# A change to a kernel

A Trainium2 kernel in raw Bass. Each change is traced through the code before it is run; then its result is given, and at the end why.

## The inputs

From the reference program:

~~~python
D_MODEL = 1024
BATCH = 1
SEQ = 512
DEPTH = 1
D_MIX = D_MODEL
D_PLE = 256
DA = D_MIX // 2
HA = 4
DA_V = DA // HA
DA_QK = DA_V // 2
DB = D_MIX - DA
HB = 16
DB_H = DB // HB
D_IN = 3 * DA + 3 * DB
GRID_W = 64
WIN_R = 8
WIN_C = 16
Q_COLS = 16
K_COLS = 32
ROPE_THETA = 10000.0
EPS = 1e-6
Q_BLOCK = 128
NEG = -1e30
N_GROUPS = 4
EXPERTS_PER_GROUP = 8
N_EXPERTS = N_GROUPS * EXPERTS_PER_GROUP
TOP_K = 2
D_EXPERT = 512
MOE_BLOCK = 128
DEPTH_2 = 2
CTX_LEN = 256
NORM_EPS = 1e-6
N_MIXERS = 2
GQA_HEADS = 16
GQA_KV_HEADS = 4
GQA_GROUP = GQA_HEADS // GQA_KV_HEADS
GQA_HEAD_DIM = 64
GQA_WIDTH = GQA_HEADS * GQA_HEAD_DIM
GQA_KV_WIDTH = GQA_KV_HEADS * GQA_HEAD_DIM
GQA_IN_COLS = 2 * GQA_KV_WIDTH + 2 * GQA_WIDTH
GQA_CTX_COLS = 2 * GQA_KV_WIDTH
MLA_HEADS = 16
MLA_NOPE = 64
MLA_ROPE = 32
MLA_V = 64
MLA_Q_LORA = 384
MLA_KV_LORA = 256
MLA_WIDTH = MLA_HEADS * MLA_V
MLA_CTX_COLS = MLA_KV_LORA + MLA_ROPE
MLA_IN_COLS = MLA_CTX_COLS + MLA_Q_LORA + MLA_WIDTH
def setup_inputs(seed=0):
    out = dict(first_inputs(seed))
    for name, value in second_inputs(seed + 1).items():
        if name != "x":
            out[name + "_2"] = value
    return out
def setup_inputs(seed=0):
    import zlib
    import numpy as np
    out = dict(_drawn_inputs(seed))
    spreads = {}
    factors = {'g_qa': 3.269,
     'g_ka': 3.58,
     'lam_k2': 8.0,
     'g_qb': 8.0,
     'g_kb': 8.0,
     'rpb': 2.919,
     'g_plg': 8.0,
     'g_ple': 6.802,
     'ctx_2': 7.205,
     'c_ctx_2': 2.834,
     'l0_b_mod_2': 8.0,
     'l0_norm_2': 8.0,
     'l0_q_norm_2': 8.0,
     'l0_k_norm_2': 8.0,
     'l1_b_mod_2': 8.0,
     'l1_norm_2': 8.0,
     'l1_kv_a_norm_2': 8.0,
     'l1_q_a_norm_2': 8.0,
     'l1_w_q_b_2': 4.831,
     'l1_q_norm_2': 8.0,
     'l1_k_nope_norm_2': 8.0,
     'l1_k_rope_norm_2': 8.0}
    for name, (base, spread) in spreads.items():
        noise = np.random.default_rng([zlib.crc32(name.encode()), seed]).standard_normal(out[name].shape)
        drawn = base * np.exp(spread * noise) if base else spread * noise
        out[name] = __import__('jax').numpy.asarray(drawn.astype(out[name].dtype))
    for name, factor in factors.items():
        out[name] = (out[name] * factor).astype(out[name].dtype)
    return out
~~~

## The kernel

This version passes the check below. Parts that the changes do not touch are left out, as marked.

~~~python
import math
from contextlib import ExitStack, contextmanager
import numpy as np
import concourse.bass as bass
import concourse.mybir as mybir
from concourse.alu_op_type import AluOpType as ALU
F32 = mybir.dt.float32
I32 = mybir.dt.int32
ACT = mybir.ActivationFunctionType
AX = mybir.AxisListType
ds = bass.ds
P = 128
D = 1024
DK = D // P
GRID_W, ROWS, CB = 64, 8, 16
SEQ, CTX = 512, 256
XT, CT = SEQ // P, CTX // P
AT = XT + CT
# ... lines 19 to 22 left out
N_GROUPS, PER_GROUP, D_EXPERT = 4, 8, 512
N_EXPERTS = N_GROUPS * PER_GROUP
CAP = 64
MAX_BLOCKS = 2 * SEQ // CAP + N_EXPERTS
# ... lines 27 to 61 left out
def constants():
# ... lines 63 to 67 left out
    fields = dict(
        ident=np.eye(P, dtype=np.float32),
        ones=np.ones((P, P), np.float32),
        before=np.triu(np.ones((P, P), np.float32), 1),
# ... lines 72 to 79 left out
        block_no=np.tile(np.arange(MAX_BLOCKS, dtype=np.float32), (P, 1)),
# ... lines 81 to 86 left out
def slot_ids():
    tok = np.arange(XT)[None, :] * P + np.arange(P)[:, None]
    out = np.zeros((P, 2, XT, 2), np.int32)
    for s in range(2):
        out[:, s, :, 0] = 2 * tok
        out[:, s, :, 1] = 2 * (s * SEQ + tok)
    return out.reshape(P, -1)
def half_ids():
    h = np.zeros((P, 2), np.int32)
    h[P // 2:] = 1
    return h
# ... lines 98 to 126 left out
def stage(nc, name, start=0, software_dma=(), **sems):
    made = {k: [nc.alloc_semaphore(f"{name}_{k}{'' if n is None else i}") for i in range(n or 1)]
            for k, n in sems.items()}
    every = [x for got in made.values() for x in got]
    if start:
        for k, got in made.items():
            for x in got:
                if k not in software_dma:
                    nc.gpsimd.sem_inc(x, start)
    with nc.Block() as block:
        yield block, {k: got if sems[k] else got[0] for k, got in made.items()}
    nc.clear_and_free_semaphores(every)
    nc.all_engine_barrier(sem_only=True)
class Chain:
    def __init__(self, eng, sem, base=0):
        self.eng, self.sem, self.base, self.n = eng, sem, base, 0
# ... lines 143 to 156 left out
    chain(dve.scalar_tensor_tensor(out=v, in0=root, scalar=0.5, in1=v, op0=ALU.mult, op1=ALU.add))
# ... lines 158 to 160 left out
def norm_transpose(nc, name, m, src, K, T, gain, shift, out, spill=None):
    W = K * P
# ... lines 163 to 165 left out
    with ExitStack() as c:
        sb = lambda n, s: c.enter_context(nc.sbuf_tensor(f"{name}_{n}", s, F32))
        squares, xn = sb("squares", [P, W]), sb("xn", [P, 2, W])
# ... lines 169 to 171 left out
        with stage(nc, name, start=1, act_chain=None, dve_chain=None, sd_done=2, rs_done=2, xn_done=2,
                   turned=2, out_done=2, spilled=2) as (block, s):
            @block.scalar
            def _(act):
                def body(i):
                    chain = Chain(act, s["act_chain"], 1 + 2 * i)
                    for p in range(2):
# ... lines 179 to 181 left out
                        act.activation(sd[:, p:p + 1], ss[:, p:p + 1], ACT.Sqrt, bias=m["eps"],
                                       scale=1.0 / W).then_inc(s["sd_done"][p], 1)
# ... lines 184 to 186 left out
            def _(dve):
                def body(i):
# ... lines 189 to 200 left out
                    for p in range(2):
# ... lines 202 to 207 left out
                        else:
                            chain(dve.tensor_tensor(o, v, of_tile(gain, t), ALU.mult))
                            dve.tensor_tensor(o, o, of_tile(shift, t), ALU.add).then_inc(s["out_done"][p], 1)
# ... lines 211 to 221 left out
            if spill is not None:
                @block.sync
                def _(sp):
                    def body(i):
                        for p in range(2):
                            sp.wait_ge(s["xn_done"][p], 1 + i + 1)
                            sp.dma_start(spill[ds(2 * i + p, 1)].rearrange("a p d -> p (a d)"), xn[:, p, :]).then_inc(s["spilled"][p], 16)
# ... lines 229 to 231 left out
def dense(nc, name, lhs, KT, T, w, n_chunks, width, emit, both=True, col0=0, links=0):
    pairs, NB, H = n_chunks // 2, 4, T // 2
    with ExitStack() as c:
        wb = c.enter_context(nc.sbuf_tensor(f"{name}_w", [P, 2, KT, width], F32))
        tmp = c.enter_context(nc.sbuf_tensor(f"{name}_tmp", [P, 2, width], F32))
        ps = c.enter_context(nc.psum_tensor(f"{name}_ps", [P, NB, 512], F32))
        with stage(nc, name, start=1, loaded=2, mm=NB, ev=NB, dve_chain=None, act_chain=None) as (block, s):
# ... lines 239 to 243 left out
            def _(sp):
                def load(i, cp):
                    sp.dma_start(wb[:, cp], src[:, :, ds(col0 + (2 * i + cp) * width, width)]).then_inc(s["loaded"][cp], 16)
# ... lines 247 to 274 left out
            def emptying(eng, is_act, sem):
                units = [u for u in range(2 * T) if not both or u % 2 == is_act]
                def body(i, cps):
                    chain = Chain(eng, sem, 1 + i * (len(units) * links))
                    for u in units:
# ... lines 280 to 282 left out
                        eng.wait_ge(s["mm"][b], 1 + i * H + u // NB + 1)
                        emit(eng, is_act, u % T, 2 * i + u // T, ps[:, b, 0:width], tmp[:, is_act], chain).then_inc(s["ev"][b], 1)
                        if links:
                            eng.wait_ge(s["ev"][b], 1 + i * H + u // NB + 1)
# ... lines 287 to 294 left out
def dense_t(nc, name, act_t, KT, tokens, w, col0, n_chunks, emit):
    pieces = [(a, min(512, tokens - a)) for a in range(0, tokens, 512)]
    NB, CW = 4, 512
    with ExitStack() as c:
        wb = c.enter_context(nc.sbuf_tensor(f"{name}_w", [P, 2, KT, CW], F32))
        ps = c.enter_context(nc.psum_tensor(f"{name}_ps", [P, NB, 512], F32))
        with stage(nc, name, start=1, loaded=2, mm=NB, ev=NB) as (block, s):
# ... lines 302 to 305 left out
            def _(sp):
                for cc in range(n_chunks):
# ... lines 308 to 310 left out
                    sp.dma_start(wb[:, cc % 2], src[:, :, col0 + cc * CW:col0 + (cc + 1) * CW]).then_inc(s["loaded"][cc % 2], 16)
# ... lines 312 to 326 left out
def head_norms(nc, name, m, T, jobs):
    J = len(jobs)
    with ExitStack() as c:
        sb = lambda n, s: c.enter_context(nc.sbuf_tensor(f"{name}_{n}", s, F32))
# ... lines 331 to 333 left out
        with stage(nc, name, start=1, squared=None, summed=None, rooted=None, scaled=None, turned=None, done=None, dve_chain=None) as (block, s):
            @block.scalar
            def _(act):
                def body(t):
# ... lines 338 to 340 left out
                    for j, (x, H, d, _, _) in enumerate(jobs):
                        act.wait_ge(s["summed"], 1 + t * J + j + 1)
                        act.wait_ge(s["scaled"], 1 + t * J)
                        act.activation(st[j][:, 1, :], st[j][:, 0, :], ACT.Sqrt, bias=m["eps"], scale=1.0 / d).then_inc(s["rooted"], 1)
                loop(act, T, body)
            @block.vector
            def _(dve):
                def body(t):
                    chain = Chain(dve, s["dve_chain"], 1 + t * (5 * J + sum(1 for q in jobs if q[4])))
                    for j in range(J):
                        dve.wait_ge(s["squared"], 1 + t * J + j + 1)
                        dve.wait_ge(s["rooted"], 1 + t * J)
                        dve.tensor_reduce(st[j][:, 0, :], sq[j][:], AX.X, ALU.add).then_inc(s["summed"], 1)
                    for j, (x, H, d, cos, rot) in enumerate(jobs):
                        dve.wait_ge(s["rooted"], 1 + t * J + j + 1)
                        chain(inverse_root(dve, chain, st[j][:, 0, :], st[j][:, 1, :], d, st[j][:, 3, :], st[j][:, 2, :]))
                        dve.tensor_tensor(x(t), x(t), st[j][:, 2, :].unsqueeze(2).to_broadcast([P, H, d]), ALU.mult).then_inc(s["scaled"], 1)
                    turns = 0
                    for j, (x, H, d, cos, rot) in enumerate(jobs):
# ... lines 360 to 364 left out
                        if rot:
# ... lines 366 to 368 left out
                            dve.tensor_tensor(xr, xr, tw[j][:], ALU.add).then_inc(s["done"], 1)
                        else:
                            dve.tensor_tensor(x(t), x(t), cc, ALU.mult).then_inc(s["done"], 1)
                loop(dve, T, body)
            @block.gpsimd
            def _(pool):
                def body(t):
                    for j, (x, H, d, cos, rot) in enumerate(jobs):
# ... lines 377 to 380 left out
                        pool.wait_ge(s["done"], 1 + t * J)
# ... lines 382 to 390 left out
def attention(nc, name, m, pairs, U, nh, dv, q_src, k_src, v_src, out, gate=None, split=False,
              stage_k=(True, True), combine=None, bias=None, tiles=XT, ktiles=XT):
    NU = len(U)
    R = split or P
    NS = nh if split else 1
    KT = ktiles
    heads = 1 if combine is not None else nh
    W = 1024 if KT > 4 else 512
# ... lines 399 to 401 left out
        cut = [list(range(lo, hi))] if n <= 3 and bias is not None else [list(range(lo, lo + (n + 1) // 2)), list(range(lo + (n + 1) // 2, hi))]
        pieces.append([x for x in cut])
    order = [(p, u, i) for p in range(2) for u in range(NU) for i in range(nh)]
# ... lines 405 to 410 left out
    with ExitStack() as c:
        sb = lambda n, s: c.enter_context(nc.sbuf_tensor(f"{name}_{n}", s, F32))
# ... lines 413 to 418 left out
        S = c.enter_context(nc.psum_tensor(f"{name}_S", [P, 4, 512], F32))
# ... lines 420 to 429 left out
        with stage(nc, name, start=1, staged=2, vstaged=2, zeroed=None, tq=None, tk=None, eq=None, ek=None, scored=4,
# ... lines 431 to 441 left out
            def _(pool):
                if not split:
                    pool.memset(kT[:], 0.0).then_inc(s["zeroed"], 1)
                def body(i):
# ... lines 446 to 460 left out
                    for p in range(2):
                        for u, (t, lo, hi) in enumerate(U):
                            b, before = par(p, u)
                            for x in range(nh):
# ... lines 465 to 468 left out
                                pool.tensor_tensor(w, w, rc[:, b, x:x + 1].to_broadcast([P, (hi - lo) * P]), ALU.mult).then_inc(s["weighted"][x], 1)
                loop(pool, pairs, body)
            @block.sync
            def _(sp):
# ... lines 473 to 484 left out
                def refill(i):
                    for p in range(2):
                        sp.wait_ge(s["tq"], 1 + 2 * i + p + 1)
                        sp.sem_inc(s["reload"], 1)
                        sp.wait_ge(s["tk"], 1 + sum(stage_k) * i + sum(stage_k[:p + 1]))
                        sp.sem_inc(s["reload"], 1)
                        for b in range(2):
                            sp.wait_ge(s["pv"][b], 1 + i * NU + sum(1 for y in range((p + 1) * NU) if y % 2 == b))
                            sp.sem_inc(s["reload"], 1)
                        if bias is not None:
                            sp.wait_ge(s["em_done"][p], 1 + i + 1)
                        sp.sem_inc(s["reload"], 1)
# ... lines 497 to 580 left out
            def empty_weights(eng, act, i, p, u, x):
                b, before = par(p, u)
                for n, kts in enumerate(pieces[u]):
# ... lines 584 to 586 left out
                    eng.wait_ge(s["turned"][bank], 1 + i * per_bank + use + 1)
                    eng.wait_ge(s["pv"][b], 1 + i * NU + before)
                    copy(nc, eng, act, pT[:, b, x, kts[0]:kts[-1] + 1, :],
                         Tp[:, bank, 0:len(kts) * P].rearrange("p (k q) -> p k q", q=P)).then_inc(s["emptied"][bank], 1)
            def highest(dve, i, p, u, x):
# ... lines 592 to 595 left out
                if bias is None:
                    dve.wait_ge(s["exped"][x], 1 + count(i, p, u))
                    dve.tensor_reduce(nm[:, b, x:x + 1], scores_of(x, lo, n), AX.X, ALU.max, negate=True).then_inc(s["maxed"][x], 1)
                else:
# ... lines 600 to 606 left out
                    dve.tensor_tensor(w, scores_of(x, 0, n).rearrange("p (d r k) -> p d r k", r=WIN_R, k=CB),
                                      EM[:, p, x, at:at + n], ALU.add).then_inc(s["maxed"][x], 1)
                    dve.wait_ge(s["maxed"][x], 1 + count(i, p, u) + 1)
                    dve.tensor_reduce(nm[:, b, x:x + 1], pr[:, b, x, 0:n * P], AX.X, ALU.max, negate=True).then_inc(s["lowered"][x], 1)
            def invert(dve, i, p, u, x, chain):
                b, before = par(p, u)
                dve.wait_ge(s["exped"][x], 1 + count(i, p, u) + 1)
                if combine is not None and x == 1:
                    chain(dve.reciprocal(rc[:, b, 1:2], sm[:, b, 1:2]))
                    dve.tensor_scalar(rc[:, b, 1:2], rc[:, b, 1:2], combine, None, ALU.mult).then_inc(s["inverted"][1], 1)
# ... lines 617 to 619 left out
            def _(dve):
                def body(i):
                    chain = Chain(dve, s["dve_chain"], 1 + i * 2 * NU)
                    for p in range(2):
# ... lines 624 to 633 left out
                        for u in range(NU):
                            if combine is not None:
# ... lines 636 to 639 left out
                                w0, w1 = pr[:, b, 0, 0:(hi - lo) * P], pr[:, b, 1, 0:(hi - lo) * P]
                                dve.scalar_tensor_tensor(out=w0, in0=w0, scalar=rc[:, b, 0:1], in1=w1, op0=ALU.mult,
                                                         op1=ALU.add).then_inc(s["weighted"][0], 1)
# ... lines 643 to 697 left out
def bias_table(nc, name, m, rpb, table):
# ... lines 699 to 701 left out
    with ExitStack() as c:
        pad = c.enter_context(nc.sbuf_tensor(f"{name}_pad", [P, 2, wide], F32))
        with stage(nc, name, zero=None, loaded=None, stored=None) as (block, s):
# ... lines 705 to 708 left out
            def _(sp):
# ... lines 710 to 712 left out
                for cc in range(CB):
                    sp.dma_start(table[cc].rearrange("(a h) (r c) -> (h r) a c", a=2, c=3 * CB),
                                 pad[0:q, :, CB - 1 - cc:CB - 1 - cc + 3 * CB]).then_inc(s["stored"], 16)
                sp.wait_ge(s["stored"], 16 * CB)
def scale_tables(nc, name, jobs):
    with stage(nc, name, chain=None) as (block, s):
# ... lines 719 to 734 left out
def modulation(nc, name, m, w, b_cols, b_gate, norm, gain, shift, gate, conds):
    NC = 3 * D // 512
    with ExitStack() as c:
        sb = lambda n, s: c.enter_context(nc.sbuf_tensor(f"{name}_{n}", s, F32))
        wb = sb("w", [P, 2, DK, 1024])
        sc = sb("silu", [P, DK, 2])
# ... lines 741 to 745 left out
        with stage(nc, name, loaded=2, silu=None, mm=None, zeroed=None, rows_done=None, turned=None,
# ... lines 747 to 749 left out
            def _(sp):
                sp.dma_start(bg[:], b_gate).then_inc(s["bg"], 16)
                for x in range(3):
                    if x == 2:
                        sp.wait_ge(s["mm"], 1)
                    sp.dma_start(wb[:, x % 2], src[:, :, x * 1024:(x + 1) * 1024]).then_inc(s["loaded"][x % 2], 16)
            @block.scalar
            def _(act):
                act.activation(sc[:], m["cond"].rearrange("p (k c) -> p k c", c=2), ACT.Silu).then_inc(s["silu"], 1)
            @block.tensor
            def _(pe):
                pe.wait_ge(s["silu"], 1)
# ... lines 762 to 779 left out
            def _(dve):
# ... lines 781 to 790 left out
                for t in range(AT):
                    x = 0 if t < XT else 1
                    for half in range(2):
# ... lines 794 to 797 left out
                        chain(dve.tensor_tensor(g, cols[:, :, 32 * (2 + half) + x], bb, ALU.add))
                        chain(dve.scalar_tensor_tensor(out=g, in0=g, scalar=1.0, in1=norm[:, half * 4:half * 4 + 4], op0=ALU.add, op1=ALU.mult))
                dve.wait_ge(s["spread"], 1)
                dve.wait_ge(s["bg"], 16)
                for j in range(2):
                    for x in range(conds):
                        chain(dve.tensor_tensor(gate[:, x, j * 512:(j + 1) * 512], pg[:, 2 * j + x, :], bg[:, j * 512:(j + 1) * 512], ALU.add))
def first_of(dve, chain, out, x, top, prio, best, n):
    shape = list(x.shape)
    chain(dve.tensor_tensor(out, x, top.unsqueeze(2).to_broadcast(shape), ALU.is_equal))
# ... lines 808 to 814 stand in the diff
        wr, L = sb("wr", [P, DK, NL]), sb("L", [P, XT, NL])
        top_g, best, sum_g = sb("top_g", [P, XT]), sb("best", [P, XT]), sb("sum_g", [P, XT])
        G, z = sb("G", [P, XT, N_GROUPS]), sb("z", [P, XT, N_GROUPS])
        picked = sb("picked", [P, XT, N_GROUPS, PER_GROUP])
        el = sb("el", [P, XT, PER_GROUP])
        E = sb("E", [P, 2, XT, PER_GROUP])
        top_e = sb("top_e", [P, 2, XT])
        ratio, wt = sb("ratio", [P, XT]), sb("wt", [P, 2, XT])
        O = sb("O", [P, 2, XT, N_GROUPS, PER_GROUP])
        A = sb("A", [P, XT, N_EXPERTS])
# ... lines 825 to 828 left out
        cnt, nb, upto, start, one = (sb(x, [P, N_EXPERTS]) for x in ("cnt", "nb", "upto", "start", "one"))
        cmp, be = sb("cmp", [P, MAX_BLOCKS, N_EXPERTS]), sb("be", [P, MAX_BLOCKS])
        pl = c.enter_context(nc.psum_tensor(f"{name}_pl", [P, XT, P], F32))
        pk = c.enter_context(nc.psum_tensor(f"{name}_pk", [P, 8, N_EXPERTS], F32))
        with stage(nc, name, loaded=None, logits=None, chosen=None, ranked=None, chain=None, low=None, exped=None,
                   init=None, table=None, put=None) as (block, s):
            @block.sync
            def _(sp):
                sp.dma_start(slots, slots_init).then_inc(s["init"], 16)
                sp.dma_start(wr[:], w_router.rearrange("(k p) n -> p k n", p=P)).then_inc(s["loaded"], 16)
                sp.dma_start(ids[:].rearrange("p a b c -> p (a b c)"), slot_ids_dram).then_inc(s["loaded"], 16)
# ... lines 840 to 859 left out
            def _(dve):
# ... lines 861 to 865 left out
                dve.tensor_tensor(z[:], LG, top_g[:].unsqueeze(2).to_broadcast([P, XT, N_GROUPS]), ALU.subtract).then_inc(s["low"], 1)
# ... lines 867 to 879 left out
                dve.tensor_tensor(A[:], flat(O[:, 0]), flat(O[:, 1]), ALU.add).then_inc(s["chosen"], 1)
# ... lines 881 to 896 left out
                chain(dve.tensor_tensor_scan(upto[:], one[:], nb[:], 0.0, ALU.mult, ALU.add))
                chain(dve.tensor_tensor(start[:], upto[:], nb[:], ALU.subtract))
                chain(dve.tensor_scalar(start[:], start[:], float(CAP), None, ALU.mult))
                chain(dve.tensor_tensor(pos[:], pk[:, 0:XT, :], start[:].unsqueeze(1).to_broadcast([P, XT, N_EXPERTS]), ALU.add))
                for x in range(2):
                    chain(dve.tensor_tensor(A[:], flat(O[:, x]), pos[:], ALU.mult))
                    chain(dve.tensor_reduce(dest[:, x], A[:], AX.X, ALU.add))
                chain(dve.tensor_copy(dest_i[:], dest[:]))
                chain(dve.tensor_tensor(cmp[:], upto[:].unsqueeze(1).to_broadcast([P, MAX_BLOCKS, N_EXPERTS]),
                                        m["block_no"].unsqueeze(2).to_broadcast([P, MAX_BLOCKS, N_EXPERTS]), ALU.is_le))
# ... lines 907 to 913 stand in the diff
                pool.wait_ge(s["table"], 1)
                for n in range(2 * XT):
# ... lines 916 to 1041 stand in the diff
        with stage(nc, name, loaded=2, chain=None) as (block, s):
            @block.sync
            def _(sp):
                for x in range(2):
                    sp.dma_start(y[:, x], ys[x * SEQ:(x + 1) * SEQ, :].rearrange("(t p) d -> p t d", p=P)).then_inc(s["loaded"][x], 16)
            @block.vector
            def _(dve):
                chain = Chain(dve, s["chain"])
# ... lines 1050 to 1052 left out
def load(nc, name, pairs):
    with stage(nc, name, sp_in=None, act_in=None) as (block, s):
        @block.sync
        def _(sp):
            for out, in_ in pairs[0::2]:
                sp.dma_start(out, in_).then_inc(s["sp_in"], 16)
            sp.wait_ge(s["sp_in"], 16 * len(pairs[0::2]))
        if len(pairs) > 1:
            @block.scalar
            def _(act):
                for out, in_ in pairs[1::2]:
                    act.dma_start(out, in_).then_inc(s["act_in"], 16)
                act.wait_ge(s["act_in"], 16 * len(pairs[1::2]))
def lambda_scalar(nc, name, m, neg_lam):
    with ExitStack() as c:
        prod = c.enter_context(nc.sbuf_tensor(f"{name}_prod", [P, 2, 64], F32))
        dots = c.enter_context(nc.sbuf_tensor(f"{name}_dots", [P, 2], F32))
        with stage(nc, name, chain=None, dots=None, exped=None) as (block, s):
            v = m["lam"].rearrange("p (a b d) -> p a b d", a=2, b=2)
            @block.vector
            def _(dve):
                chain = Chain(dve, s["chain"])
                chain(dve.tensor_tensor(prod[:], v[:, :, 0], v[:, :, 1], ALU.mult))
                dve.tensor_reduce(dots[:], prod[:], AX.X, ALU.add).then_inc(s["dots"], 1)
# ... lines 1077 to 1083 left out
def sub_norm(nc, name, m, o, heads):
    with ExitStack() as c:
        sb = lambda n, s: c.enter_context(nc.sbuf_tensor(f"{name}_{n}", s, F32))
# ... lines 1087 to 1089 left out
        with stage(nc, name, sq=None, summed=None, rooted=None, chain=None) as (block, s):
            @block.scalar
            def _(act):
                for h in range(heads):
                    act.activation(sq[:, h], o[:, h], ACT.Square).then_inc(s["sq"], 1)
                for h in range(heads):
                    act.wait_ge(s["summed"], h + 1)
                    act.activation(root[:, h], ps[:, h], ACT.Sqrt, bias=m["eps"], scale=1.0 / P).then_inc(s["rooted"], 1)
# ... lines 1098 to 1110 left out
def add_side(nc, name, m, g_ple, y, gate, h):
    with ExitStack() as c:
        sb = lambda n, s: c.enter_context(nc.sbuf_tensor(f"{name}_{n}", s, F32))
        sq, st, wide = sb("sq", [P, D]), sb("st", [P, 4, XT]), sb("g", [P, D])
        with stage(nc, name, chain=None, act_chain=None, rooted=None, loaded=None) as (block, s):
# ... lines 1116 to 1119 left out
            def _(act):
# ... lines 1121 to 1123 left out
                act.activation(st[:, 1], st[:, 0], ACT.Sqrt, bias=m["eps"], scale=1.0 / D).then_inc(s["rooted"], 1)
# ... lines 1125 to 1146 left out
def build(nc, A, prm_at, const_at, stop=None, dbg=None):
    with ExitStack() as top:
        def sb(c, name, shape, dt=F32):
            return c.enter_context(nc.sbuf_tensor(name, shape, dt))
        prm = sb(top, "params", [P, sum(n for _, n in prm_at.values())])
        cst = sb(top, "consts", [P, sum(n for _, n in const_at.values())])
        m = {k: prm[:, a:a + n] for k, (a, n) in prm_at.items()}
        m.update({k: cst[:, a:a + n] for k, (a, n) in const_at.items()})
        hx = sb(top, "residual", [P, AT, D])
# ... lines 1156 to 1162 stand in the diff
            if stop == key:
                load(nc, "dbg", [(dbg, ap)])
                return True
        load(nc, "load", [(prm[:], A["params"]), (cst[:], A["consts"]),
                          (hx[:, 0:XT], rows(A["x"])), (hx[:, XT:AT], rows(A["ctx"]))])
        if debug("load", hx[:, 0:XT]): return
        with ExitStack() as c:
            oT = sb(c, "mix_out", [P, DK, SEQ])
            with ExitStack() as cc:
                proj = sb(cc, "mix_proj", [P, XT, 3 * D])
                bias_table(nc, "rpb", m, A["rpb"], table)
                with ExitStack() as ca:
                    aT = sb(ca, "mix_in", [P, DK, SEQ])
# ... lines 1176 to 1201 left out
                attention(nc, "diff", m, 2, [(t, 0, XT) for t in range(XT)], 2, P, group(0), group(512), group(1024),
                          lambda i, p: oT[:, ds(2 * i + p, 1), :].rearrange("p a t -> p (a t)"), combine=neg_lam[:])
                sub_norm(nc, "subn", m, oT[:, 0:4], 4)
                if debug("diff", oT[:, 0:4]): return
                attention(nc, "near", m, 2, [(t, max(t - 1, 0), min(t + 2, XT)) for t in range(XT)], 4, NA_D,
                          group(1536), group(2048), group(2560),
                          lambda i, p: oT[:, ds(4 + 2 * i + p, 1), :].rearrange("p a t -> p (a t)"), bias=table)
                if debug("near", oT[:, 4:8]): return
# ... lines 1210 to 1222 stand in the diff
            side, sg = sb(c, "side", [P, XT, D]), sb(c, "side_gate", [P, XT, D])
            with ExitStack() as cc:
                pT = sb(cc, "side_in", [P, 2, SEQ])
                load(nc, "load_p", [(pT[:], A["p_t"].rearrange("(k p) t -> p k t", p=P))])
                dense(nc, "side_w", tokens_of(pT), 2, XT, A["w_ple"], 2, 512, store_to(nc, side, 512))
                aT = sb(cc, "plg_in", [P, DK, SEQ])
                norm_transpose(nc, "plg_norm", m, lambda t: hx[:, ds(t, 1), :].rearrange("p a d -> p (a d)"), DK, XT, m["g_plg"], None, aT)
                sg_raw = lambda eng, is_act, t, cidx, ps, tmp, chain: copy(nc, eng, is_act, sg[:, t, ds(cidx * 512, 512)], ps)
                dense(nc, "plg_w", tokens_of(aT), DK, XT, A["w_plg"], 2, 512, sg_raw)
            with stage(nc, "sigm", done=None) as (block, s):
                @block.scalar
                def _(act):
                    for t in range(XT):
                        act.activation(sg[:, t], sg[:, t], ACT.Sigmoid).then_inc(s["done"], 1)
            add_side(nc, "side_add", m, A["g_ple"], side, sg[:], hx)
        if debug("h3", hx[:, 0:XT]): return
        with ExitStack() as c:
# ... lines 1240 to 1242 left out
            with ExitStack() as cc:
                proj = sb(cc, "l0_proj", [P, AT, 1536])
                with ExitStack() as ca:
                    aT = sb(ca, "l0_in", [P, DK, AT * P])
# ... lines 1247 to 1270 left out
        with ExitStack() as c:
# ... lines 1272 to 1274 left out
            with ExitStack() as cc:
                latent, q_low = sb(cc, "l1_latent", [P, AT, 288]), sb(cc, "l1_q_low", [P, XT, 384])
                with ExitStack() as ca:
                    aT = sb(ca, "l1_in", [P, DK, AT * P])
# ... lines 1279 to 1313 left out
            dense(nc, "l1_o", tokens_of(gT), DK, XT, A["l1_w_out"], 2, 512, add_gated(hx, gate), both=False, links=1)
        load(nc, "store", [(rows(A["out"]), hx[:, 0:XT])])
def arrays(a):
    order = token_order()
    f = lambda k: np.ascontiguousarray(np.asarray(a[k]))
    prm_at, prm = parameters(a)
    const_at, cst = constants()
    init = slot_table()
    ins = dict(
# ... lines 1323 to 1329 stand in the diff
        l1_w_out=f("l1_w_out_2"),
    )
    return {k: np.ascontiguousarray(v) for k, v in ins.items()}, prm_at, const_at
def kernel(**inputs):
    import concourse.bacc as bacc
    from concourse.bass_utils import run_bass_kernel_spmd
    ins, prm_at, const_at = arrays(inputs)
    nc = bacc.Bacc("TRN2", target_bir_lowering=False, num_devices=1)
    A = {k: nc.dram_tensor(f"in_{k}", v.shape, mybir.dt.from_np(v.dtype), kind="ExternalInput").ap() for k, v in ins.items()}
    A["out"] = nc.dram_tensor("out", (SEQ, D), F32, kind="ExternalOutput").ap()
    build(nc, A, prm_at, const_at)
    r = run_bass_kernel_spmd(nc, [{f"in_{k}": v for k, v in ins.items()}], core_ids=[0])
    got = np.asarray(r.results[0]["out"])
# ... lines 1343 to 1345 left out
~~~

## The check

Each version is built for the chip and then run in the instruction-level simulator with its race detector on. The run must end, and the outputs must be finite and agree with the reference within bounds. A version can fail by a data race, a semaphore race, a deadlock, NaN or inf, wrong values, a read of memory that it has not written, or a refusal by the build. The simulator fills memory that was never written with NaN and refuses most reads of bytes that still belong to an earlier tile.

## Change 1, to the kernel above

~~~diff
--- before.py
+++ after.py
@@ -808,7 +808,7 @@
     chain(dve.tensor_tensor(out, out, prio.unsqueeze(1).to_broadcast(shape), ALU.mult))
     chain(dve.tensor_reduce(best, out, AX.X, ALU.max))
     chain(dve.tensor_tensor(out, out, best.unsqueeze(2).to_broadcast(shape), ALU.is_equal))
-def route(nc, name, m, act_t, w_router, slots_init, slot_ids_dram, slots, block_expert, n_blocks):
+def route(nc, name, m, act_t, w_router, slots_init, slot_ids_dram, slots, block_expert, n_pairs):
     NL = N_GROUPS + N_EXPERTS
     with ExitStack() as c:
         sb = lambda n, s, dt=F32: c.enter_context(nc.sbuf_tensor(f"{name}_{n}", s, dt))
@@ -907,7 +907,11 @@
                 chain(dve.tensor_reduce(be[:], cmp[:], AX.X, ALU.add))
                 chain(dve.tensor_scalar(be[:], be[:], float(N_EXPERTS - 1), None, ALU.min))
                 chain(dve.tensor_copy(block_expert, be[0:1, :]))
-                dve.tensor_copy(n_blocks, upto[0:1, N_EXPERTS - 1:N_EXPERTS]).then_inc(s["table"], 1)
+                even = m["block_no"].rearrange("p (i a) -> p i a", a=2)[:, :, 0]
+                total = upto[:, N_EXPERTS - 1:N_EXPERTS]
+                chain(dve.tensor_tensor(be[:, 0:MAX_BLOCKS // 2], even, total.to_broadcast([P, MAX_BLOCKS // 2]), ALU.is_lt))
+                chain(dve.tensor_reduce(total, be[:, 0:MAX_BLOCKS // 2], AX.X, ALU.add))
+                dve.tensor_copy(n_pairs, total[0:1]).then_inc(s["table"], 1)
             @block.gpsimd
             def _(pool):
                 pool.wait_ge(s["init"], 16)
@@ -916,126 +920,145 @@
                     pool.indirect_dma_start(out=slots, out_offset=bass.IndirectOffsetOnAxis(ap=dest_i[:, n // XT, n % XT:n % XT + 1], axis=0),
                                             in_=rows[:, n // XT, n % XT, :], in_offset=None).then_inc(s["put"], 16)
                     pool.wait_ge(s["put"], 16 * (n + 1))
-def expert_blocks(nc, name, m, block_expert, n_blocks, slots, halves, xn, w1, w3, w2, ys):
+def expert_blocks(nc, name, m, block_expert, n_pairs, slots, halves, xn, w1, w3, w2, ys):
     H2 = D_EXPERT // 2
     FK = D_EXPERT // P
+    FIRST = 2
+    TB = MAX_BLOCKS + 2
     with ExitStack() as c:
         sb = lambda n, s, dt=F32: c.enter_context(nc.sbuf_tensor(f"{name}_{n}", s, dt))
-        w1b, w3b, w2b = sb("w1", [P, DK, D_EXPERT]), sb("w3", [P, DK, D_EXPERT]), sb("w2", [P, FK, D])
-        meta, index = sb("meta", [P, 4], I32), sb("index", [P, 2], I32)
-        out_index, weight = sb("out_index", [P, 1], I32), sb("weight", [P, 1])
-        xg, xT = sb("xg", [P, D // 2]), sb("xT", [P, 4, P])
-        sact, hid, hT, yb = sb("silu", [P, H2]), sb("hid", [P, H2]), sb("hT", [P, 2, P]), sb("y", [P, D // 2])
-        hv = sb("halves", [P, 2], I32)
+        w1b, w3b, w2b = sb("w1", [P, 2, DK, D_EXPERT]), sb("w3", [P, 2, DK, D_EXPERT]), sb("w2", [P, 2, FK, D])
+        meta, index = sb("meta", [P, TB, 4], I32), sb("index", [P, 2, TB], I32)
+        xg, xT = sb("xg", [P, 2, D // 2]), sb("xT", [P, 4, P])
+        sact, hid, hT, yb = sb("silu", [P, H2]), sb("hid", [P, H2]), sb("hT", [P, 2, P]), sb("y", [P, 2, D // 2])
+        hv, current = sb("halves", [P, 2], I32), sb("current", [P, 2, 2], I32)
         bank = lambda n: c.enter_context(nc.psum_tensor(f"{name}_{n}", [P, 512], F32))
         px, p1, p3, ph, py = bank("px"), bank("p1"), bank("p3"), bank("ph"), bank("py")
         x_rows = xn.rearrange("t (a d) -> (t a) d", a=2)
         y_rows = ys.rearrange("t (a d) -> (t a) d", a=2)
-        with stage(nc, name, start=1, software_dma=("hv", "meta", "got", "put"),
-                   hv=None, w1=None, w3=None, w2=None, meta=None, idx=None, got=None, x_turned=None, x_in=None,
-                   h1=None, h3=None, silu=None, hid=None, h_turned=None, h_in=None, y=None, y_out=None, cur=None, gather_go=None, scatter_go=None, copy_go=None,
-                   put=None, stored=None) as (block, s):
-            trips = lambda eng: eng.value_load(n_blocks, min_val=1, max_val=MAX_BLOCKS)
+        with stage(nc, name, start=FIRST, software_dma=("got", "put"), halves=None, w1=2, w3=2, w2=2, idx=None,
+                   got=2, x_turned=None, x_in=None, h1=None, h3=None, silu=None, hid=None, h_turned=None,
+                   h_in=None, y=None, y_out=None, current=None, go=None, put=2) as (block, s):
+            trips = lambda eng: eng.value_load(n_pairs, min_val=1, max_val=MAX_BLOCKS // 2)
             @block.sync
             def _(sp):
-                with sp.Fori(0, trips(sp)) as b:
-                    e = sp.value_load(block_expert[:, ds(b, 1)], min_val=0, max_val=N_EXPERTS - 1)
-                    sp.wait_ge(s["h1"], 1 + b)
-                    sp.dma_start(w1b[:], w1[ds(e, 1)].rearrange("a (k p) n -> p (a k) n", p=P)).then_inc(s["w1"], 16)
-                    sp.wait_ge(s["h3"], 1 + b)
-                    sp.dma_start(w3b[:], w3[ds(e, 1)].rearrange("a (k p) n -> p (a k) n", p=P)).then_inc(s["w3"], 16)
-                    sp.wait_ge(s["y"], 1 + b)
-                    sp.dma_start(w2b[:], w2[ds(e, 1)].rearrange("a (k p) n -> p (a k) n", p=P)).then_inc(s["w2"], 16)
+                sp.dma_start(hv[:], halves).then_inc(s["halves"], 16)
+                with sp.Fori(0, trips(sp)) as i:
+                    for p in range(2):
+                        e = sp.value_load(block_expert[:, ds(2 * i + p, 1)], min_val=0, max_val=N_EXPERTS - 1)
+                        for w, wb, got, done in ((w1, w1b, "w1", "h1"), (w3, w3b, "w3", "h3"), (w2, w2b, "w2", "y")):
+                            sp.wait_ge(s[done], FIRST + 2 * i + p - 1)
+                            sp.dma_start(wb[:, p], w[ds(e, 1)].rearrange("a (k p) n -> p (a k) n", p=P)).then_inc(s[got][p], 16)
             @block.gpsimd
             def _(pool):
-                def fetch(b):
-                    for h in range(2):
-                        pool.dma_start(meta[h * CAP:(h + 1) * CAP, :], slots[ds(b * CAP, CAP), :]).then_inc(s["meta"], 16)
-                    pool.wait_ge(s["meta"], 32 * b + 32)
-                    pool.tensor_tensor(index[:], meta[:, 0:2], hv[:], ALU.add).then_inc(s["idx"], 1)
-                    pool.wait_ge(s["idx"], 1 + b + 1)
-                    pool.wait_ge(s["x_turned"], 1 + b)
-                    pool.sem_inc(s["gather_go"], 1)
-                    pool.indirect_dma_start(out=xg[:], out_offset=None, in_=x_rows,
-                                            in_offset=bass.IndirectOffsetOnAxis(ap=index[:, 0:1], axis=0)).then_inc(s["got"], 16)
-                pool.dma_start(hv[:], halves).then_inc(s["hv"], 16)
-                pool.wait_ge(s["hv"], 16)
-                fetch(0)
-                with pool.Fori(0, trips(pool)) as b:
-                    pool.wait_ge(s["y_out"], 1 + b)
-                    pool.sem_inc(s["copy_go"], 1)
-                    pool.tensor_copy(out_index[:], index[:, 1:2]).then_inc(s["cur"], 1)
-                    pool.tensor_copy(weight[:], meta[:].bitcast(F32)[:, 2:3]).then_inc(s["cur"], 1)
-                    pool.wait_ge(s["cur"], 1 + 2 * b + 2)
-                    pool.wait_ge(s["got"], 16 * b + 16)
-                    fetch(b + 1)
-                    pool.wait_ge(s["y_out"], 1 + b + 1)
-                    pool.sem_inc(s["scatter_go"], 1)
-                    pool.indirect_dma_start(out=y_rows, out_offset=bass.IndirectOffsetOnAxis(ap=out_index[:], axis=0),
-                                            in_=yb[:], in_offset=None).then_inc(s["put"], 16)
-                    pool.wait_ge(s["put"], 16 * b + 16)
-                    pool.sem_inc(s["stored"], 1)
-                pool.wait_ge(s["got"], 16)
+                def indices(which, p, b):
+                    pool.tensor_copy(current[:, which, p:p + 1], index[:, which, ds(b, 1)]).then_inc(s["current"], 1)
+                def gather(p):
+                    pool.indirect_dma_start(out=xg[:, p, :], out_offset=None, in_=x_rows,
+                                            in_offset=bass.IndirectOffsetOnAxis(ap=current[:, 0, p:p + 1], axis=0)).then_inc(s["got"][p], 16)
+                for h in range(2):
+                    pool.dma_start(meta[h * CAP:(h + 1) * CAP], slots.rearrange("(b s) f -> s b f", s=CAP)).then_inc(s["put"][h], 16)
+                pool.wait_ge(s["put"][0], 16)
+                pool.wait_ge(s["put"][1], 16)
+                pool.wait_ge(s["halves"], FIRST + 16)
+                pool.tensor_tensor(index[:], meta[:, :, 0:2].rearrange("p b a -> p a b"), hv[:].unsqueeze(2).to_broadcast([P, 2, TB]), ALU.add).then_inc(s["idx"], 1)
+                pool.wait_ge(s["idx"], FIRST + 1)
+                for p in range(2):
+                    indices(0, p, p)
+                    pool.wait_ge(s["current"], FIRST + p + 1)
+                    gather(p)
+                with pool.Fori(0, trips(pool)) as i:
+                    for p in range(2):
+                        pool.wait_ge(s["x_turned"], FIRST + 2 * i + p + 1)
+                        pool.sem_inc(s["go"], 1)
+                        pool.wait_ge(s["got"][p], 16 * i + 16)
+                        pool.sem_inc(s["go"], 1)
+                        pool.wait_ge(s["put"][p], 16 * i + 16)
+                        pool.sem_inc(s["go"], 1)
+                        indices(0, p, 2 * i + p + 2)
+                        indices(1, p, 2 * i + p)
+                        pool.wait_ge(s["current"], FIRST + 2 + 4 * i + 2 * p + 2)
+                        pool.sem_inc(s["go"], 1)
+                        gather(p)
+                        pool.wait_ge(s["y_out"], FIRST + 2 * i + p + 1)
+                        pool.sem_inc(s["go"], 1)
+                        pool.wait_ge(s["put"][1 - p], 16 * (i + p) + 16)
+                        pool.sem_inc(s["go"], 1)
+                        pool.indirect_dma_start(out=y_rows, out_offset=bass.IndirectOffsetOnAxis(ap=current[:, 1, p:p + 1], axis=0),
+                                                in_=yb[:, p, :], in_offset=None).then_inc(s["put"][p], 16)
+                pairs = trips(pool)
+                for p in range(2):
+                    pool.wait_ge(s["got"][p], 16 * pairs + 16)
+                    pool.sem_inc(s["go"], 1)
+                    pool.wait_ge(s["put"][p], 16 * pairs + 16)
+                    pool.sem_inc(s["go"], 1)
             @block.tensor
             def _(pe):
-                def turn_x(b):
-                    pe.wait_ge(s["got"], 16 * b + 16)
+                def turn_x(p, i):
+                    pe.wait_ge(s["got"][p], 16 * i + 16)
                     for j in range(4):
-                        last = pe.transpose(px[:, j * P:(j + 1) * P], xg[:, j * P:(j + 1) * P], m["ident"])
+                        last = pe.transpose(px[:, j * P:(j + 1) * P], xg[:, p, j * P:(j + 1) * P], m["ident"])
                     last.then_inc(s["x_turned"], 1)
-                turn_x(0)
-                with pe.Fori(0, trips(pe)) as b:
-                    pe.wait_ge(s["x_in"], 1 + b + 1)
-                    for got, wb, out, done, used in ((s["w1"], w1b, p1, s["h1"], s["silu"]), (s["w3"], w3b, p3, s["h3"], s["hid"])):
-                        pe.wait_ge(got, 1 + 16 * b + 16)
-                        pe.wait_ge(used, 1 + b)
-                        for k in range(DK):
-                            x = xT[:, k % 4, (k // 4) * CAP:(k // 4 + 1) * CAP]
+                turn_x(0, 0)
+                with pe.Fori(0, trips(pe)) as i:
+                    for p in range(2):
+                        b = 2 * i + p
+                        pe.wait_ge(s["x_in"], FIRST + b + 1)
+                        for got, wb, out, done, used in (("w1", w1b, p1, "h1", "silu"), ("w3", w3b, p3, "h3", "hid")):
+                            pe.wait_ge(s[got][p], FIRST + 16 * i + 16)
+                            pe.wait_ge(s[used], FIRST + b)
+                            for k in range(DK):
+                                x = xT[:, k % 4, (k // 4) * CAP:(k // 4 + 1) * CAP]
+                                for h in range(2):
+                                    last = pe.matmul(out[h * CAP:(h + 1) * CAP, 0:H2], x, wb[:, p, k, h * H2:(h + 1) * H2],
+                                                     start=(k == 0), stop=(k == DK - 1))
+                            last.then_inc(s[done], 1)
+                        turn_x(1 - p, i + p)
+                        pe.wait_ge(s["hid"], FIRST + b + 1)
+                        for j in range(2):
+                            last = pe.transpose(ph[:, j * P:(j + 1) * P], hid[:, j * P:(j + 1) * P], m["ident"])
+                        last.then_inc(s["h_turned"], 1)
+                        pe.wait_ge(s["w2"][p], FIRST + 16 * i + 16)
+                        pe.wait_ge(s["h_in"], FIRST + b + 1)
+                        pe.wait_ge(s["y_out"], FIRST + b)
+                        for f in range(FK):
+                            x = hT[:, f % 2, (f // 2) * CAP:(f // 2 + 1) * CAP]
                             for h in range(2):
-                                last = pe.matmul(out[h * CAP:(h + 1) * CAP, 0:H2], x, wb[:, k, h * H2:(h + 1) * H2],
-                                                 start=(k == 0), stop=(k == DK - 1))
-                        last.then_inc(done, 1)
-                    turn_x(b + 1)
-                    pe.wait_ge(s["hid"], 1 + b + 1)
-                    for j in range(2):
-                        last = pe.transpose(ph[:, j * P:(j + 1) * P], hid[:, j * P:(j + 1) * P], m["ident"])
-                    last.then_inc(s["h_turned"], 1)
-                    pe.wait_ge(s["w2"], 1 + 16 * b + 16)
-                    pe.wait_ge(s["h_in"], 1 + b + 1)
-                    pe.wait_ge(s["y_out"], 1 + b)
-                    for f in range(FK):
-                        x = hT[:, f % 2, (f // 2) * CAP:(f // 2 + 1) * CAP]
-                        for h in range(2):
-                            last = pe.matmul(py[h * CAP:(h + 1) * CAP, :], x, w2b[:, f, h * 512:(h + 1) * 512],
-                                             start=(f == 0), stop=(f == FK - 1))
-                    last.then_inc(s["y"], 1)
+                                last = pe.matmul(py[h * CAP:(h + 1) * CAP, :], x, w2b[:, p, f, h * 512:(h + 1) * 512],
+                                                 start=(f == 0), stop=(f == FK - 1))
+                        last.then_inc(s["y"], 1)
             @block.scalar
             def _(act):
-                with act.Fori(0, trips(act)) as b:
-                    act.wait_ge(s["h1"], 1 + b + 1)
-                    act.wait_ge(s["hid"], 1 + b)
-                    act.activation(sact[:], p1[:, 0:H2], ACT.Silu).then_inc(s["silu"], 1)
-                    act.wait_ge(s["y"], 1 + b + 1)
-                    act.wait_ge(s["cur"], 1 + 2 * b + 2)
-                    act.wait_ge(s["stored"], 1 + b)
-                    act.activation(yb[:], py[:], ACT.Copy, scale=weight[:, 0:1]).then_inc(s["y_out"], 1)
+                with act.Fori(0, trips(act)) as i:
+                    for p in range(2):
+                        b = 2 * i + p
+                        act.wait_ge(s["h1"], FIRST + b + 1)
+                        act.wait_ge(s["hid"], FIRST + b)
+                        act.activation(sact[:], p1[:, 0:H2], ACT.Silu).then_inc(s["silu"], 1)
+                        act.wait_ge(s["y"], FIRST + b + 1)
+                        act.wait_ge(s["put"][p], 16 * i + 16)
+                        act.activation(yb[:, p, :], py[:], ACT.Copy,
+                                       scale=meta[:].bitcast(F32)[:, ds(b, 1), 2]).then_inc(s["y_out"], 1)
             @block.vector
             def _(dve):
                 gain = m["g_ffn"].rearrange("p (h j) -> p j h", h=2).unsqueeze(3).to_broadcast([P, 4, 2, CAP])
                 def take_x(b):
-                    dve.wait_ge(s["x_turned"], 1 + b + 1)
+                    dve.wait_ge(s["x_turned"], FIRST + b + 1)
+                    dve.wait_ge(s["h3"], FIRST + b)
                     dve.tensor_tensor(xT[:].rearrange("p j (h q) -> p j h q", h=2),
                                       px[:].rearrange("p (j h q) -> p j h q", j=4, h=2), gain, ALU.mult).then_inc(s["x_in"], 1)
                 take_x(0)
-                with dve.Fori(0, trips(dve)) as b:
-                    dve.wait_ge(s["silu"], 1 + b + 1)
-                    dve.wait_ge(s["h3"], 1 + b + 1)
-                    dve.wait_ge(s["h_turned"], 1 + b)
-                    dve.tensor_tensor(hid[:], p3[:, 0:H2], sact[:], ALU.mult).then_inc(s["hid"], 1)
-                    take_x(b + 1)
-                    dve.wait_ge(s["h_turned"], 1 + b + 1)
-                    dve.wait_ge(s["y"], 1 + b)
-                    dve.tensor_copy(hT[:].rearrange("p j q -> p (j q)"), ph[:, 0:2 * P]).then_inc(s["h_in"], 1)
+                with dve.Fori(0, trips(dve)) as i:
+                    for p in range(2):
+                        b = 2 * i + p
+                        dve.wait_ge(s["silu"], FIRST + b + 1)
+                        dve.wait_ge(s["h3"], FIRST + b + 1)
+                        dve.wait_ge(s["h_turned"], FIRST + b)
+                        dve.tensor_tensor(hid[:], p3[:, 0:H2], sact[:], ALU.mult).then_inc(s["hid"], 1)
+                        take_x(b + 1)
+                        dve.wait_ge(s["h_turned"], FIRST + b + 1)
+                        dve.wait_ge(s["y"], FIRST + b)
+                        dve.tensor_copy(hT[:].rearrange("p j q -> p (j q)"), ph[:, 0:2 * P]).then_inc(s["h_in"], 1)
 def add_experts(nc, name, ys, h):
     with ExitStack() as c:
         y = c.enter_context(nc.sbuf_tensor(f"{name}_y", [P, 2, XT, D], F32))
@@ -1156,7 +1179,7 @@
         rows = lambda v: v.rearrange("(t p) d -> p t d", p=P)
         tiles = lambda v, w: v.rearrange("p (t w) -> p t w", w=w)
         table = nc.dram_tensor("bias_rows", [CB, NA_HEADS, (2 * WIN_R - 1) * 3 * CB], F32).ap()
-        slots = nc.dram_tensor("slots", [(MAX_BLOCKS + 1) * CAP, 4], I32).ap()
+        slots = nc.dram_tensor("slots", [(MAX_BLOCKS + 2) * CAP, 4], I32).ap()
         xn = nc.dram_tensor("expert_in", [SEQ, D], F32).ap()
         ys = nc.dram_tensor("expert_out", [2 * SEQ + CAP, D], F32).ap()
         def debug(key, ap):
@@ -1210,13 +1233,13 @@
             dense(nc, "mix_out_w", tokens_of(oT), DK, XT, A["w_out"], 2, 512, add_to(hx), both=False)
         if debug("h1", hx[:, 0:XT]): return
         with ExitStack() as c:
-            block_expert, n_blocks = sb(c, "block_expert", [P, MAX_BLOCKS], I32), sb(c, "n_blocks", [P, 1], I32)
+            block_expert, n_pairs = sb(c, "block_expert", [P, MAX_BLOCKS], I32), sb(c, "n_pairs", [P, 1], I32)
             with ExitStack() as cc:
                 aT = sb(cc, "ffn_in", [P, DK, SEQ])
                 norm_transpose(nc, "ffn_norm", m, lambda t: hx[:, ds(t, 1), :].rearrange("p a d -> p (a d)"), DK, XT, m["g_ffn"], None, aT,
                                spill=xn.rearrange("(t p) d -> t p d", p=P))
-                route(nc, "route", m, aT, A["w_router"], A["slots_init"], A["slot_ids"], slots, block_expert[0:1, :], n_blocks[0:1, :])
-            expert_blocks(nc, "exp", m, block_expert[0:1, :], n_blocks[0:1, :], slots, A["halves"], xn, A["w1"], A["w3"], A["w2"], ys)
+                route(nc, "route", m, aT, A["w_router"], A["slots_init"], A["slot_ids"], slots, block_expert[0:1, :], n_pairs[0:1, :])
+            expert_blocks(nc, "exp", m, block_expert[0:1, :], n_pairs[0:1, :], slots, A["halves"], xn, A["w1"], A["w3"], A["w2"], ys)
         add_experts(nc, "moe_add", ys, hx)
         if debug("h2", hx[:, 0:XT]): return
         with ExitStack() as c:
@@ -1323,7 +1346,7 @@
         params=prm, consts=cst, x=f("x")[0][order], ctx=f("ctx_2")[0], p_t=f("p")[0, 0][order].T,
         rpb=f("rpb")[0], w_in=f("w_in")[0], w_out=f("w_out")[0],
         w_router=np.concatenate([f("w_rg")[0], f("w_re")[0]], 1),
-        slots_init=np.concatenate([init, init[:CAP]]), slot_ids=slot_ids(), halves=half_ids(),
+        slots_init=np.concatenate([init, init[:2 * CAP]]), slot_ids=slot_ids(), halves=half_ids(),
         **wide_parameters(a), w1=f("w1")[0], w3=f("w3")[0], w2=f("w2")[0], w_plg=f("w_plg")[0], w_ple=f("w_ple")[0],
         l0_w_mod=f("l0_w_mod_2"), l0_w_in=f("l0_w_in_2"), l0_w_out=f("l0_w_out_2"),
         l1_w_mod=f("l1_w_mod_2"), l1_w_in=f("l1_w_in_2"), l1_w_kv_b=f("l1_w_kv_b_2"), l1_w_q_b=f("l1_w_q_b_2"),
~~~

### Trace

1. Hunks in order.
- `route` signature: `n_blocks` becomes `n_pairs`.
- `route` tail on the Vector engine: `be[:, 0:24]` and `upto[:, 31:32]` are reused to make `n_pairs`, and `table` moves to the last copy.
- `expert_blocks`: weight buffers, `xg` and `yb` get two slots. `meta` is [P,50,4], `index` [P,2,50], `current` [P,2,2]. `w1,w3,w2,got,put` become pairs of semaphores and `FIRST = 2`. All five engine programs are rewritten; PSUM stays `px,p1,p3,ph,py`.
- DRAM `slots` grows to 50*64 rows, and `slots_init` gains `init[:2*CAP]`.
- `build`: renames.

2. Pair count. MAX_BLOCKS = 1024/64 + 32 = 48. `even` is the block numbers 0,2,..,46, shape [P,24]. `is_lt` against `total` gives ceil(total/2) ones: total 33 gives 0..32, which is 17 pairs. Does the reduce overwrite `upto` while it is still needed? `start` and `cmp` read `upto` in earlier chained operations, and the compare reading `total` is chained in front of the reduce. `be` was copied to `block_expert` in a chained instruction before being overwritten. The final copy writes [1,1] I32 from `total[0:1]`, and every partition holds the same sum. Closed.

3. Shapes of the tables. `slots.rearrange("(b s) f -> s b f", s=CAP)` is [64,50,4], equal to `meta[h*CAP:(h+1)*CAP]`. Dim 0 is the partition on the SBUF side, so the partition rule holds. The init array: the old form appended 64 rows for a 49-block table, so its base covers 48 blocks and 128 more rows make 50. Each DMA has 64*50 = 3200 short runs, about 200 per engine over 16 engines, well below the HWDGE count limit; for Pool's ring the Trainium skill (Debugging Trainium Hangs) warns only of the 16 KiB per partition carveout. 3200 16-byte descriptors are 50 KiB per side, against rings spread over 16 partitions, so no overflow is shown.

4. Prologue on Pool. `put[0]` and `put[1]` start at 0 and each gets 16 from one half of `meta`; `halves` starts at 2 and reaches 18 = `FIRST + 16`. All three are waited on before `index` is made. `index[:, a, b] = meta[:, b, a] + hv[:, a]`: the view `p a b` and the broadcast `hv` agree. Integer add with all operands int32 is exact on this engine. `idx` reaches 3, awaited by `FIRST + 1`. The copies for blocks 0 and 1 take `current` to 3 and 4, each awaited before its gather. The Pool add and copies read their own partitions only, and `idx` and `current` are awaited before `index` and `current` are read, so the cross-core warning does not bite.

5. Pool loop, slot p, block b = 2i+p.
- b=0: `x_turned >= 3`, `got[0] >= 16`, `put[0] >= 16`. Then the copies take `current` to 6; the wait is 2+2+0+0+2 = 6.
- b=1: `current` 8, wait 2+2+0+2+2 = 8. b=10 (i=5): 22 incs before, 24 after, value 26; wait 4+20+2 = 26.
- Is `current[:,0,p]` overwritten under a gather? `got[p] >= 16*i+16` covers the gather of block b. Is `current[:,1,p]` overwritten under a scatter? After meta and i scatters, `put[p]` is 16+16i, exactly the wait. `xg[:, p]` is free after `x_turned >= FIRST+b+1`.
- Last block 47: `index[..., 49]` is read, inside 50.

6. Scatter order. Do dummy rows written by two blocks collide? Before scatter b, Pool waits `put[1-p] >= 16*(i+p)+16`. For p=0 slot 1 has had i scatters, value 16+16i. For p=1 slot 0 has had i+1, value 16(i+1)+16. Both are full completions, and slot p's own predecessor was awaited. So at most one scatter is in flight and no semaphore has two DMAs in flight, which is the hazard the Trainium skill (DMA: Bandwidth & Descriptors) describes. Closed by that wait.

7. Sync engine. Block b reuses slot p after b-2: `h1 >= 2+b-1`. At b=0 the wait is 1 and at b=1 it is 2, both met. At b=2 it is 3, meaning h1 of block 0 done. `h3` guards `w3b` and `y` guards `w2b` the same way. `w1[p]` after DMA i is 2+16(i+1), the Tensor engine's wait. The next DMA on that semaphore starts only after a matmul that followed the full wait. `block_expert` index stays at 47 or less.

8. Tensor engine. `turn_x(1-p, i+p)`: at p=0 it turns block 2i+1 with `got[1] >= 16i+16`; at p=1 block 2i+2 with `got[0] >= 16(i+1)+16`. Gathers were issued in Pool's block b-1 or the prologue. Is `px` overwritten before it is read? The block began with `x_in >= FIRST+b+1`. `p1` waits for `silu >= FIRST+b`, `p3` for `hid >= FIRST+b`, `py` for `y_out >= FIRST+b`; `ph` was consumed before `h_in` of block b-1, awaited there. Five tensors, five banks, and the two 64-partition halves are separate quadrants for start.

9. Vector engine. Is `xT` overwritten while block b's matmuls read it? `take_x(b+1)` waits `h3 >= FIRST+b+1`, and h3 is last after h1 in matmul order. `hid` waits for `h_turned >= FIRST+b`, `hT` for `y >= FIRST+b`. `take_x(0)` has `h3 >= 2`, met by start.

10. Scalar engine. `yb[:, p]` is rewritten after `put[p] >= 16i+16`, the scatter of b-2. At b=0 that wait names only the lower half of `meta`. Is the upper half ordered? `y >= 3` follows `got[0]`, whose gather was issued after Pool waited `put[1] >= 16`, so yes. The scale is `meta[:].bitcast(F32)[:, ds(b, 1), 2]`, shape [P,1], a pointer operand whose offset is held in a register. ScalarE takes [128,1] pointers, but the Trainium skill does not say whether their address may be dynamic. This remains a build risk.

11. Odd total. The extra block is total itself: its slots hold the init rows, its expert is clamped to 31, and partly filled blocks already used such rows. The lines of `slot_table` are left out. The old prefetch already gathered through an init-only block; the scatter of one is new but uses the same kind of rows.

12. Cycles. PE block b needs gather b+1, issued in Pool block b-1 before its `y_out` wait. Scalar block b needs scatter b-2. SP block b needs `y` of b-2. All point backwards, so no cycle exists. At exit with N pairs, `got[p]` and `put[p]` reach 16N+16, as the closing waits ask; `turn_x(0, N)` and `take_x(2N)` are served by the last gather. Slot 1's surplus gather is covered by its closing wait before semaphores are cleared.

13. Space. Weights 96 KiB, the rest about 14 KiB, residual 24 KiB: far below about 208 KiB, with parameters and constants not fully printed.

14. Weighing. All counts and slot reuses close. The riskiest new access is the dynamic read of `meta` by the Scalar engine; its data order is closed by `y`, its encoding is not shown to fail. The overwrite of `current[:, 1, p]` is closed by `put[p] >= 16*i+16`. The forecast is a pass, with build refusal the main remaining doubt.

Verdict before the run: it passes the check (chance of passing: 81 in 100).

### Result

The version passed the check.

## Why change 1 passed

A near version failed with a data race:

~~~text
RaceCondition: Single-core race (core 0)
WRITE(expert_out) without proper synchronization with prior op WRITE(expert_out) that updates exp_put0 to 32, but this WRITE only waited on exp_put0 >= 16 since its last clear or decrement (34 increments before that are not counted). Both are SDMA packets (numbered per (queue, engine) ring, over the whole run, in the order their producers registered them): prior is packet #13 on SWDGE queue 0 (qPoolDynamic) engine 3; current is packet #15 on SWDGE queue 0 (qPoolDynamic) engine 3: same ring (engine 3), but no packet from #13 up to (not including) #15 carries DMB or WB, and a bit on the later pa [cut]
[cut]
~~~

From that version to this one:

~~~diff
--- before.py
+++ after.py
@@ -982,4 +982,6 @@
                         gather(p)
                         pool.wait_ge(s["y_out"], FIRST + 2 * i + p + 1)
+                        pool.sem_inc(s["go"], 1)
+                        pool.wait_ge(s["put"][1 - p], 16 * (i + p) + 16)
                         pool.sem_inc(s["go"], 1)
                         pool.indirect_dma_start(out=y_rows, out_offset=bass.IndirectOffsetOnAxis(ap=current[:, 1, p:p + 1], axis=0),
~~~

The place most likely to break is the scatter into `y_rows`. Slots now alternate, so scatter b sits on `put[p]` and scatter b-1 on `put[1 - p]`. Waiting on the own semaphore alone orders only b-2. The line that orders the neighbour is `pool.wait_ge(s["put"][1 - p], 16 * (i + p) + 16)`.

In block 1 (i=0, p=1) it asks `put[0] >= 32`: 16 from the `meta` load plus 16 from scatter 0. The near version lacks that line. Its message names a prior WRITE to `expert_out` taking `exp_put0` to 32 and a later WRITE that had waited only for 16, which is likely scatter 0 against scatter 1. Both were on one SWDGE ring, and that gave no order.

The Trainium skill (DMA: Bandwidth & Descriptors) states the same rule: two DMAs through one engine are not ordered, and the full completion count is. The earlier kernel was protected by one semaphore, with `pool.wait_ge(s["put"], 16 * b + 16)` straight after each scatter. Whether unordered scatters would harm a chip is not run. The printed lines do not show which rows two blocks share.

The trace in hindsight. The forecast was right. Step 6 decided it: with the wait on the other slot, i scatters (p=0) or i+1 (p=1) are complete, so one scatter is in flight. Step 12 has one slip: "are served by the last gather". The last gather issued is slot 1's, for block 2N+1; `turn_x(0, N)` is served by slot 0's last gather, issued one block earlier. Its semaphore total 16N+16 is right. Step 2 rested on the left-out body of `Chain`; step 3's base size and step 11's rows rested on the left-out `slot_table`. The pass settles step 10's doubt for the build: `meta[:].bitcast(F32)[:, ds(b, 1), 2]` is accepted as a scale. A chip run of it is not run.

To carry over. When one DMA completion semaphore is split by buffer slot, check that DMAs in different slots that may write the same rows of a DRAM tensor still wait for each other's full count, since a shared queue does not order them.
